# A change to a kernel

A Trainium2 kernel in raw Bass. Each change is traced through the code before it is run; then its result is given, and at the end why.

## The inputs

From the reference program:

~~~python
D_MODEL = 1024
BATCH = 1
SEQ = 256
DEPTH = 2
GRID_W = 64
CTX_LEN = 256
QBLK = 128
ROPE_THETA = 10000.0
EPS = 1e-6
POOL_GROUPS = 4
POOL_CH = 64
POOL_DIM = POOL_GROUPS * POOL_CH
POOL_WINDOWS = (2, 4, 8, 16)
HEAD_DIM = 64
GQA_HEADS = 12
GQA_KV_HEADS = 4
GQA_GROUP = GQA_HEADS // GQA_KV_HEADS
GQA_Q_DIM = GQA_HEADS * HEAD_DIM
GQA_KV_DIM = GQA_KV_HEADS * HEAD_DIM
L0_IN = POOL_DIM + GQA_Q_DIM + 2 * GQA_KV_DIM
L0_MIX = POOL_DIM + GQA_Q_DIM
MLA_HEADS = 8
MLA_NOPE = 64
MLA_ROPE = 32
MLA_QK = MLA_NOPE + MLA_ROPE
MLA_V = 64
MLA_Q_LORA = 384
MLA_KV_LORA = 256
NA_HEADS = 8
NA_HEAD_DIM = 64
NA_DIM = NA_HEADS * NA_HEAD_DIM
NA_ROWS = 8
NA_COLS = 16
L1_IN = MLA_Q_LORA + MLA_KV_LORA + MLA_ROPE + 3 * NA_DIM
L1_MIX = MLA_HEADS * MLA_V + NA_DIM
FFN_DIM = -(-8 * D_MODEL // (3 * 256)) * 256
D_MIX = D_MODEL
GLA_HEADS = 4
GLA_DK = 64
GLA_DV = 128
GLA_QK = GLA_HEADS * GLA_DK
GLA_WIDTH = GLA_HEADS * GLA_DV
GLA_LOWRANK = 16
GLA_TAU = 16.0
GLA_CHUNK = 64
def setup_inputs(seed=0):
    out = dict(first_inputs(seed))
    for name, value in second_inputs(seed + 1).items():
        if name != "x":
            out[name + "_2"] = value
    return out
def setup_inputs(seed=0):
    import zlib
    import numpy as np
    out = dict(_drawn_inputs(seed))
    spreads = {}
    factors = {'l0_norm_mix': 2.675,
     'l0_pool_scale': 2.695,
     'l0_q_gain': 8.0,
     'l0_k_gain': 8.0,
     'l1_norm_mix': 7.551,
     'l1_mla_q_a_gain': 8.0,
     'l1_mla_kv_a_gain': 6.71,
     'l1_mla_q_gain': 8.0,
     'l1_mla_k_gain': 8.0,
     'l1_na_q_gain': 8.0,
     'l1_na_k_gain': 8.0,
     'l1_na_rpb': 8.0,
     'norm1_w_2': 4.784,
     'gla_a_b_2': 4.927,
     'gla_norm_w_2': 8.0,
     'conv_b_2': 30.759,
     'ssd_norm_w_2': 31.259,
     'norm2_w_2': 3.755,
     'final_norm_w_2': 8.113,
     'd_skip_2': 8.0}
    for name, (base, spread) in spreads.items():
        noise = np.random.default_rng([zlib.crc32(name.encode()), seed]).standard_normal(out[name].shape)
        drawn = base * np.exp(spread * noise) if base else spread * noise
        out[name] = jnp.asarray(drawn.astype(out[name].dtype))
    for name, factor in factors.items():
        out[name] = (out[name] * factor).astype(out[name].dtype)
    return out
~~~

## The kernel

This version passes the check below. Parts that the changes do not touch are left out, as marked.

~~~python
import itertools
from contextlib import ExitStack
import numpy as np
import concourse.bass as bass
from concourse import mybir
F32 = mybir.dt.float32
BF16 = mybir.dt.bfloat16
I32 = mybir.dt.int32
ALU = mybir.AluOpType
ACT = mybir.ActivationFunctionType
AX = mybir.AxisListType
D, T, PB = 1024, 256, 128
KD = D // PB
EPS = 1e-6
WC = 384
SLOT, SLOTS = KD * WC, 4
# ... lines 17 to 29 left out
ROWW = 2560
COLS, _at = {}, 0
for _n, _w in (("cond", KD * 3), ("ada_b", 4 * 48), ("n_mix", 4 * KD), ("n_ffn", 4 * KD), ("qa", 3),
# ... lines 33 to 39 left out
SQ = ("ident", "tri", "trig", "blkg", "negm", "ones", "iota", "fold")
def chunks(n):
    return [(a, min(WC, n - a)) for a in range(0, n, WC)]
class Signal:
    def __init__(self, nc, ctx, name):
        self.sem = ctx.enter_context(nc.semaphore(name))
        self.base = 0
    def at(self, n):
        return self.base + n
# ... lines 49 to 52 left out
class Signals:
    def __init__(self, sig):
# ... lines 55 to 82 left out
        self.ada_kept = sig("ada_kept")
        self.ada_cols = sig("ada_cols")
        self.ada_out = sig("ada_out")
# ... lines 86 to 88 left out
class MixSignals:
    def __init__(self, sig):
        self.al_turned, self.al_kept = sig("alpha_turned"), sig("alpha_kept")
        self.la_product, self.la_made, self.softplus = sig("decay_product"), sig("decay_sum"), sig("decay_softplus")
        self.la_final, self.cums, self.decays = sig("decay_log"), sig("decay_cums"), sig("chunk_decays")
# ... lines 94 to 108 left out
    def done(self):
        for s, n in ((self.al_turned, 1), (self.al_kept, 1), (self.la_product, 1), (self.la_made, 1), (self.softplus, 1),
                     (self.la_final, 1), (self.cums, 1), (self.decays, 1), (self.decays_kept, 1), (self.bb_kept, 1),
# ... lines 112 to 122 left out
        self.sem = ctx.enter_context(nc.semaphore(name))
# ... lines 124 to 132 left out
def build(nc, ctx, d, out):
    def sb(name, shape, dt=F32):
        return ctx.enter_context(nc.sbuf_tensor(name, shape, dt))
    X, XC = sb("x_sb", [PB, 2, D]), sb("ctx_sb", [PB, 2, D])
# ... lines 137 to 140 left out
    AUX = sb("aux", [PB, 4096])
    EX = sb("extra", [PB, 5120])
    Pb, PT = sb("probs", [PB, 2, 512]), sb("probs_turned", [PB, 2, 512])
    QT, KT = sb("q_turned", [PB, 2, 256]), sb("k_turned", [PB, 2, 512])
    GB = sb("gate_rows", [PB, D])
    ADA = sb("modulations", [PB, 4, 48, 3])
# ... lines 147 to 149 left out
    CS = sb("silu_cond", [PB, KD, 32])
    SQT = sb("square_consts", [PB, len(SQ), PB])
# ... lines 152 to 154 left out
    SM = sb("small", [PB, 256])
    Z16 = sb("zeros_bf16", [PB, 512], BF16)
    PS = ctx.enter_context(nc.psum_tensor("ps", [PB, 8, 512], F32))
    ident, tri, trig, blkg, negm, ones, iota, fold = (SQT[:, i, :] for i in range(len(SQ)))
    def col(name, i=0, n=1):
        a = COLS[name][0] + i
        return COL[:, a:a + n]
# ... lines 162 to 174 left out
    S = Signals(sig)
    M = MixSignals(sig)
    plan = []
    def planned(name, n, first=0):
        plan.extend((name, first + i) for i in range(n))
    planned("ada", 6)
    planned("l0_w_in", len(chunks(1536)))
    planned("ada", 10, 6)
    planned("l0_w_out", len(chunks(D)))
    planned("ada", 3, 16)
    planned("l0_ffn", F0 // PB)
    planned("l0_ffn", F0 // PB)
    planned("ada", 3, 19)
    planned("l1_w_in", len(chunks(L1N)))
    planned("ada", 12, 22)
    planned("l1_uq", 2)
    planned("l1_ukv", 3)
    planned("ada", 7, 34)
    planned("l1_w_out", len(chunks(D)))
# ... lines 194 to 202 stand in the diff
        s = n % SLOTS
        w = min(PART, src.shape[1])
        sp.dma_start(RING[:, s, 0:w], src[:, 0:w]).then_inc(front_in[s].sem, 16)
    def load_back(sp, src, n):
        s = n % SLOTS
        w = src.shape[1]
# ... lines 209 to 259 left out
    with nc.Block() as block:
        @block.sync
        def _(sp):
            sp.dma_start(COL[:, :], d["cols"]).then_inc(first_in.sem, 16)
            sp.dma_start(SQT[:, :, :], d["squares"]).then_inc(first_in.sem, 16)
            for n in range(SLOTS):
                load_front(sp, d["ada"][n], n)
                load_back(sp, d["ada"][n], n)
            sp.wait_ge(first_in.sem, 32)
        @block.scalar
        def _(act):
            act.wait_ge(first_in.sem, 32)
            act.wait_ge(cond_cleared.sem, 1)
            act_step(act, act.activation(CS[:, :, 0:3], col("cond", 0, 3 * KD).rearrange("p (a b) -> p a b", b=3),
                                         ACT.Silu))
        @block.vector
        def _(dve):
            dve.memset(CS[:, :, :], 0.0).then_inc(cond_cleared.sem, 1)
# ... lines 278 to 282 left out
    per = WC // PB
    adar = KT[:, :, 0:WC]
    gate_row = GB[:, :]
    strips = PB // 32
    ada = ADA[:, :, :, :].rearrange("p l t c -> p (l t) c")
    def ada_products(pe, n, between=None, ahead=None):
        a = place.n
        def rows(i):
            arrived(pe, a + i)
            if i >= 2:
                pe.wait_ge(S.ada_kept.sem, S.ada_kept.at(i - 1))
            for turn_ in range(KD // strips):
                for j in range(strips):
                    k = turn_ * strips + j
                    mm = pe.matmul(PS[32 * j:32 * (j + 1), 5 + i % 2, 0:WC], CS[:, k, :],
                                   RING[:, (a + i) % SLOTS, k * WC:(k + 1) * WC],
                                   start=(turn_ == 0), stop=(turn_ == KD // strips - 1))
            mm.then_inc(S.ada_rows.sem, 1)
        rows(0)
        for i in range(n):
            if i + 1 < n:
                rows(i + 1)
# ... lines 305 to 308 left out
            pe.wait_ge(S.ada_kept.sem, S.ada_kept.at(i + 1))
            if i >= 1:
                pe.wait_ge(S.ada_out.sem, S.ada_out.at(i))
            for m in range(per):
                t = pe.matmul(PS[:, 7, 4 * m:4 * m + 3], adar[:, i % 2, m * PB:(m + 1) * PB], fold[:, 0:3],
                              start=True, stop=True)
            t.then_inc(S.ada_cols.sem, 1)
    def keep_rows(act, i):
        act.wait_ge(S.ada_rows.sem, S.ada_rows.at(i + 1))
        if i >= 2:
            act.wait_ge(S.ada_cols.sem, S.ada_cols.at(i - 1))
        release(act)
        act.activation(adar[:, i % 2, :], PS[:, 5 + i % 2, 0:WC], ACT.Copy).then_inc(S.ada_kept.sem, 1)
    def keep_cols(act, i):
        c = plan[place.n + i][1]
        act.wait_ge(S.ada_cols.sem, S.ada_cols.at(i + 1))
        act.activation(ada[:, c * per:(c + 1) * per, :],
                       PS[:, 7, 0:4 * per].rearrange("p (m c) -> p m c", c=4)[:, :, 0:3],
                       ACT.Copy).then_inc(S.ada_out.sem, 1)
# ... lines 328 to 330 left out
    def ada_bias(dve, n):
        c = plan[place.n][1]
        o = ada[:, c * per:(c + n) * per, :]
        dve.wait_ge(S.ada_out.sem, S.ada_out.at(n))
        return dve.tensor_tensor(o, o, col("ada_b", c * per, n * per).unsqueeze(2).broadcast_to([PB, n * per, 3]), ALU.add)
    def ada_done(n):
        place.n += n
        for s in (S.ada_rows, S.ada_kept, S.ada_cols, S.ada_out):
# ... lines 339 to 353 left out
    def gate_products(pe, gates):
        for g, (dst, layer, part, c) in enumerate(gates):
            for k in range(KD):
                mm = pe.matmul(PS[:, 2 * g + k // 4, k % 4 * PB:(k % 4 + 1) * PB],
                               ADA[:, layer, part * KD + k, c:c + 1].broadcast_to([PB, PB]), ident,
                               start=True, stop=True)
            mm.then_inc(S.gate_made.sem, 1)
    def keep_gate(act, g, gates):
        act.wait_ge(S.gate_made.sem, S.gate_made.at(g + 1))
        act.activation(gates[g][0], PS[:, 2 * g:2 * g + 2, :].rearrange("p a n -> p (a n)"),
                       ACT.Copy).then_inc(S.gate_kept.sem, 1)
    def modulate(streams, norm, rows=None, batch=0, gates=(), own=False, begin=(), loads=()):
        bank = lambda k: (k + 2 * len(gates)) % 5
        nb = 2 * len(streams)
        xs = [st[0][:, b, :] for st in streams for b in range(2)]
        r, ss, u = (SM[:, a:a + nb] for a in (16, 8, 20))
        with nc.Block() as block:
            feed_batch(block, batch)
            @block.scalar
            def _(act):
                for to, at, sem in begin:
                    act.dma_start(to, d[at]).then_inc(sem.sem, 16)
                for to, at in loads:
                    act.dma_start(to, at).then_inc(const_in.sem, 16)
                if rows is not None:
                    act.dma_start(ROW[:, :], d["rows"][rows].partition_broadcast(PB)).then_inc(rows_in.sem, 16)
                early = batch - 3 if begin else 0
# ... lines 381 to 387 left out
                for i in range(early, min(early + 2, batch)):
# ... lines 389 to 392 left out
                for b in range(0, nb, 2):
                    act.activation(XN[:, b, :], xs[b], ACT.Copy, scale=SM[:, 16 + b:17 + b]).then_inc(S.ready.sem, 1)
                for g in range(len(gates)):
                    keep_gate(act, g, gates)
                if begin:
                    for i in range(early + 2, batch):
                        ada_copies(act, i)
                else:
                    for i in range(batch):
                        keep_cols(act, i)
                        if i + 2 < batch:
                            keep_rows(act, i + 2)
                if rows is not None:
                    act.wait_ge(rows_in.sem, rows_in.at(16))
            @block.tensor
            def _(pe):
                turns = iter(range(KD))
                def turn_some(n):
                    for k in itertools.islice(turns, n):
# ... lines 412 to 414 left out
                        if k < 5 and bank(k) < 2 * len(gates):
# ... lines 416 to 421 left out
                if batch:
                    ada_products(pe, batch, between=lambda: gate_products(pe, gates), ahead=lambda: turn_some(5))
                else:
                    gate_products(pe, gates)
                turn_some(KD)
            @block.vector
            def _(dve):
                if begin:
                    dve.wait_ge(x_in.sem, 32)
                for b in range(1, nb, 2):
                    dve_step(dve, dve.tensor_tensor(XN[:, b, :], xs[b], xs[b], ALU.mult))
                    dve_step(dve, dve.reduce_sum(SM[:, 8 + b:9 + b], XN[:, b, :], AX.X))
# ... lines 434 to 439 left out
                if own:
                    dve_step(dve, ada_bias(dve, batch))
                for s, (_, layer, part, c) in enumerate(streams):
                    dve_step(dve, dve.scalar_tensor_tensor(
                        out=MA[:, s, :], in0=ADA[:, layer, (part + 1) * KD:(part + 2) * KD, c], scalar=1.0,
                        in1=norm, op0=ALU.add, op1=ALU.mult))
                for k in range(KD):
                    dve.wait_ge(S.turned.sem, S.turned.at(k + 1))
                    for s, (_, layer, part, c) in enumerate(streams):
                        o = slice(s * 256, s * 256 + 256)
                        kept = dve.tensor_scalar(HT[:, k, o], PS[:, bank(k), o], MA[:, s, k:k + 1],
                                                 ADA[:, layer, part * KD + k, c:c + 1], ALU.mult, ALU.add)
                    kept.then_inc(S.ht_kept.sem, 1)
                if batch and not own:
                    ada_bias(dve, batch)
# ... lines 455 to 458 left out
        S.gate_made.done(len(gates))
        S.gate_kept.done(len(gates))
        ada_done(batch)
        S.hop_a.done(1)
        S.hop_b.done(1)
        if rows is not None:
# ... lines 465 to 482 left out
    def linear(src, kt, n, blocks, store, cols_major=0, beside=None):
        a = place.n
        ch = chunks(n)
        more = cols_major // WC
        jobs = [(i, c0, w, b) for i, (c0, w) in enumerate(ch) for b in blocks(c0)]
        tiles = [(len(ch) + i, m) for i in range(more) for m in range(WC // PB)]
        total = len(jobs) + len(tiles)
        with nc.Block() as block:
# ... lines 491 to 498 left out
            def _(pe):
# ... lines 500 to 509 left out
                for q, (i, m) in enumerate(tiles):
# ... lines 511 to 515 left out
                    for k in range(kt):
                        mm = pe.matmul(PS[:, q % 8, 0:T], RING[:, slot, k * WC + m * PB:k * WC + (m + 1) * PB],
# ... lines 518 to 520 left out
            def _(dve):
# ... lines 522 to 526 left out
                for q, (i, m) in enumerate(tiles):
                    q += len(jobs)
                    dve.wait_ge(S.made.sem, S.made.at(q + 1))
                    if m == WC // PB - 1:
# ... lines 531 to 535 left out
    def projected_by(nb, gates, store, src=None):
        a, first = place.n, 2 * len(gates)
# ... lines 538 to 541 left out
        with nc.Block() as block:
# ... lines 543 to 546 left out
            def _(pe):
                gate_products(pe, gates)
# ... lines 549 to 568 left out
            def _(act):
                for g in range(len(gates)):
                    keep_gate(act, g, gates)
            @block.vector
            def _(dve):
# ... lines 574 to 576 left out
                dve.wait_ge(S.gate_kept.sem, S.gate_kept.at(len(gates)))
# ... lines 578 to 585 left out
        S.gate_made.done(len(gates))
        S.gate_kept.done(len(gates))
# ... lines 588 to 607 left out
    def cast_hi(act, which, j, n):
# ... lines 609 to 611 left out
        if which == 0:
            act.wait_ge(S.up_done.sem, n + S.up_done.at(1))
            act.activation(gu[parity(j)][0], RING[:, s, 0:2 * D], ACT.Copy).then_inc(S.hi_gu.sem, 1)
        else:
            act.wait_ge(S.down_done.sem, n + S.down_done.at(1))
            act.activation(split[parity(j)][2][0], RING[:, s, 2 * D:3 * D], ACT.Copy).then_inc(S.hi_d.sem, 1)
# ... lines 618 to 677 left out
    def ffn_parts(x, f, o, gates=None, gate=GB):
        a, n = place.n, f // PB * (NE if gates is not None else 1)
# ... lines 680 to 702 left out
        def silus(act):
            act.activation(h_hi, h, ACT.Copy).then_inc(S.hop_d.sem, 1)
# ... lines 705 to 718 left out
        def gating(dve):
# ... lines 720 to 726 left out
            if gates is None:
# ... lines 728 to 738 left out
            else:
                fc = f // PB
                def steps(e, j, c, more=2):
                    gate_of(dve, j, c, hid, T, gates[:, bass.ds(e, 1), :].rearrange("p o t -> p (o t)"))
# ... lines 743 to 764 left out
    def cast_hi_loop(act, which, j, g, before):
# ... lines 766 to 770 left out
        if which == 0:
            act.wait_ge(S.up_done.sem, n + S.up_done.at(1))
            act.activation(gu[parity(j)][0], RING[:, s, 0:2 * D], ACT.Copy).then_inc(S.hi_gu.sem, 1)
        else:
            act.wait_ge(S.down_done.sem, n + S.down_done.at(1))
            act.activation(split[parity(j)][2][0], RING[:, s, 2 * D:3 * D], ACT.Copy).then_inc(S.hi_d.sem, 1)
# ... lines 777 to 794 left out
    def moe_parts(he_hi, he_lo, put_t, fc):
# ... lines 796 to 862 left out
        def gating(dve):
# ... lines 864 to 891 left out
            for b in range(2):
                for h in range(2):
                    t = AUX[:, (2 * b + h) * 512:(2 * b + h + 1) * 512]
                    dve_step(dve, dve.tensor_tensor(t, PS[:, 4 + 2 * b + h, :], GB[:, h * 512:(h + 1) * 512], ALU.mult))
                    xo = X[:, b, h * 512:(h + 1) * 512]
                    dve.tensor_tensor(xo, xo, t, ALU.add)
        return products, silus, gating
    def head_norm(jobs, batch=0, pool=None):
        at, spots = 0, []
# ... lines 901 to 906 left out
        with nc.Block() as block:
            if batch:
                feed_batch(block, batch)
                @block.tensor
                def _(pe):
                    if pool is not None:
                        pool[0](pe)
                    ada_products(pe, batch)
            @block.vector
            def _(dve):
                for i, (v, gain, tmp, post) in enumerate(jobs):
                    dve.wait_ge(S.hop_a.sem, S.hop_a.at(i + 1))
                    if v.shape[1] > 1:
                        dve_step(dve, dve.reduce_sum(ss[:, spots[i]], tmp[i % 2], AX.X))
# ... lines 921 to 934 left out
                if batch:
                    ada_bias(dve, batch)
            @block.scalar
            def _(act):
# ... lines 939 to 947 left out
                for c in range(batch):
                    ada_copies(act, c)
        S.hop_a.done(len(jobs))
        ada_done(batch)
# ... lines 952 to 968 left out
    def attention(pairs, steps, scale, turns, qk_of, v_of, pt_of, out_of, bias_of=None):
# ... lines 970 to 988 left out
        with nc.Block() as block:
# ... lines 990 to 1043 left out
            def _(dve):
                def top_of(t, i):
# ... lines 1046 to 1054 left out
                    dve_step(dve, dve.tensor_reduce(m, sc, AX.X, ALU.max))
# ... lines 1056 to 1077 left out
            def _(act):
                def keep_turn(slot):
                    for g in slots.get(slot, ()):
                        parts, to = groups[g]
                        act.wait_ge(S.kq_turned.sem, S.kq_turned.at(g + 1))
                        act.activation(to, PS[0:to.shape[0], 7, 0:to.shape[1]], ACT.Copy).then_inc(S.kq_kept.sem, 1)
# ... lines 1084 to 1094 left out
                def copy_p(t, i):
# ... lines 1096 to 1099 left out
                    act.activation(pt_of(p, s, i)[:, :, b, :],
                                   PS[:, 4 + i, 0:kb * PB].rearrange("p (j q) -> p j q", j=kb),
                                   ACT.Copy).then_inc(S.p_copied.sem, 1)
# ... lines 1103 to 1131 left out
    modulate([(X, 0, 0, 0), (XC, 0, 0, 1)], col("n_mix", 0, KD), rows=0, batch=6, own=True,
             begin=((X[:, :, :], "x", x_in), (XC[:, :, :], "ctx", x_in), (MKG[:, :], "mask_gla", const_in),
# ... lines 1134 to 1154 left out
    def pool_scales(dve):
        dve.wait_ge(S.made.sem, S.made.at(5))
        for k in range(2):
            dve.tensor_scalar(HT[:, k, :], PS[:, 4 - 4 * k, :], col("pool", k), None, ALU.mult)
    def pool_copies(act):
        for g in range(4):
            act.wait_ge(S.made.sem, S.made.at(g + 1))
            act.activation(dT[:, g, :], PS[0:64, g, :], ACT.Copy).then_inc(S.evacuated.sem, 1)
# ... lines 1163 to 1165 left out
    head_norm([(qk[b], gain, scr, (lambda dve, b=b: rope(dve, qk[b], b, 0, rot)) if b < 2 else None)
               for b in range(4)], batch=10, pool=(pool_products, pool_scales, pool_copies, pool_done))
# ... lines 1168 to 1184 left out
    def store_both(dve, ps, b, c0, w):
        g, x = (GB, X) if b < 2 else (EX, XC)
# ... lines 1187 to 1189 left out
    projected_by(4, [(gate_row, 0, 2, 0), (ctx_gate, 0, 2, 1)], store_both, HT)
    checkpoint(nc, "l0_mix", X)
    modulate([(X, 0, 3, 0), (XC, 0, 3, 1)], col("n_ffn", 0, KD), batch=3,
             gates=[(gate_row, 0, 5, 0), (ctx_gate, 0, 5, 1)])
    ffn(X, F0, 0)
    ffn(XC, F0, T, ctx_gate)
    checkpoint(nc, "l0", X)
    checkpoint(nc, "l0c", XC)
    p1 = P[:, :].rearrange("p (b n) -> p b n", b=4)
    modulate([(X, 1, 0, 0), (XC, 1, 0, 1)], col("n_mix", KD, KD), rows=1, batch=3, own=True,
             loads=((AUX[:, :], d["na_bias"]), (EX[:, 4608:5120], d["na_mask"])))
# ... lines 1201 to 1205 left out
    linear(ht, KD, L1N, lambda c0: range(4) if c0 + WC > CKV else range(2), keep(p1), beside=mask_bias)
# ... lines 1207 to 1212 left out
    head_norm([(nh(p1[:, b, CQ:CQ + 384], 384), None, two(384, 384), None) for b in range(2)]
# ... lines 1214 to 1216 left out
              + [(nh(p1[:, b, NK:NK + 512], 64), nh(row(1, "qk")[:, 512:1024], 64), two(64, 512), None)
                 for b in range(4)], batch=12)
    turn(lambda b: p1[:, b, CQ:CQ + 384], 3, 2, lambda k: cqT[:, k, :], lambda k: col("qa", k))
    turn(lambda b: p1[:, b, CKV:CKV + 256], 2, 4, lambda k: ckvT[:, k, :], lambda k: col("kva", k))
# ... lines 1221 to 1234 left out
    head_norm([(nh(q96[:, b, :], 96), nh(row(1, "mq"), 96), t96,
                (lambda dve, b=b: rope(dve, nh(q96[:, b, :], 96)[:, :, 64:96], b, 32, rot1))) for b in range(2)]
              + [(nh(k96[:, b, :], 96), nh(row(1, "mk"), 96), t96,
                  (lambda dve, b=b: rope(dve, nh(k96[:, b, :], 96)[:, :, 64:96], b, 32, rot1)) if b < 2 else None)
                 for b in range(4)], batch=7)
# ... lines 1240 to 1257 left out
    projected_by(2, [(gate_row, 1, 2, 0)], add_gated(X), mixT)
    checkpoint(nc, "l1_mix", X)
    modulate([(X, 1, 3, 0)], col("n_ffn", KD, KD), batch=3, gates=[(gate_row, 1, 5, 0)])
    ffn(X, F0, 0)
    checkpoint(nc, "l1", X)
# ... lines 1263 to 1267 left out
    la, bb, eb, enb, ex, qe, ke, kt = (AUX[:, i * 512:(i + 1) * 512].rearrange("p (b n) -> p b n", b=2)
# ... lines 1269 to 1271 left out
    st = EX[0:64, 3072:4608].rearrange("p (h c v) -> p h c v", h=4, c=3)
# ... lines 1273 to 1276 left out
    alT, aw = QT[0:16, 0, :], QT[0:16, 1, :]
    dec = SM[0:64, 200:216]
# ... lines 1279 to 1283 left out
    y, off = Pb, PT[:, 1, :]
    x8, dt, da, cum, ecum, el = (SM[:, 32 + 16 * i:48 + 16 * i].rearrange("p (b h) -> p b h", b=2) for i in range(6))
    arow, t8, t8b = SM[:, 150:158], SM[:, 160:176], SM[:, 176:192]
    t8v, t8bv = (v.rearrange("p (b h) -> p b h", b=2) for v in (t8, t8b))
    g_ss, g_r, g_u = (SM[:, 216 + 8 * i:224 + 8 * i] for i in range(3))
    y_ss, y_r, y_u = (SM[:, 240 + 2 * i:242 + 2 * i] for i in range(3))
# ... lines 1290 to 1322 stand in the diff
        dsk = row(2, "dskip").unsqueeze(2).broadcast_to([PB, 8, 64])
        cw = lambda c, k: col("conv_w", layer * 24 + c * 4 + k)
        with nc.Block() as block:
            feed_batch(block, batch)
            @block.tensor
            def _(pe):
                for b in range(2):
                    t = pe.transpose(PS[0:16, 0, b * PB:(b + 1) * PB], p2[:, b, GA:GA + 16], ident)
                t.then_inc(M.al_turned.sem, 1)
                pe.wait_ge(M.al_kept.sem, M.al_kept.at(1))
                pe.wait_ge(const_in.sem, 112 + 16 * layer)
                for b in range(2):
# ... lines 1335 to 1359 stand in the diff
                    t.then_inc(M.xb_turned.sem, 1)
                pe.wait_ge(M.la_made.sem, M.la_made.at(1))
                pe.transpose(PS[:, 1, 0:PB], XB[:, 4, 0:PB], ident).then_inc(M.xb_turned.sem, 1)
                pe.wait_ge(M.qk_scaled.sem, M.qk_scaled.at(1))
                for h in range(4):
                    if h == 0:
# ... lines 1366 to 1377 left out
                for u in range(4):
                    if u < 2:
                        pe.wait_ge(M.xh_kept.sem, M.xh_kept.at(u + 1))
                    else:
                        pe.wait_ge(M.seg_kept.sem, M.seg_kept.at(u - 1))
                    b, g = u // 2, u % 2
                    for h in range(4):
# ... lines 1385 to 1391 stand in the diff
                    pe.wait_ge(M.qk_kept.sem, M.qk_kept.at(h + 1))
                    mm = pe.matmul(PS[:, 1 - u // 4, u % 4 * PB:(u % 4 + 1) * PB],
                                   qkT[:, h, T + b * PB:T + (b + 1) * PB], qkT[:, h, b * PB:(b + 1) * PB],
# ... lines 1395 to 1401 stand in the diff
                        pe.wait_ge(M.st_made.sem, M.st_made.at(4))
                    elif h == 0:
                        pe.wait_ge(M.qk_kept.sem, M.qk_kept.at(4))
                    elif h == 3:
                        pe.wait_ge(M.seg_kept.sem, M.seg_kept.at(3))
# ... lines 1407 to 1417 left out
                                       XB[r, 5, b * PB:(b + 1) * PB], start=True, stop=True)
                mm.then_inc(M.cb_made.sem, 1)
                pe.wait_ge(M.att_made.sem, M.att_made.at(2))
                pe.wait_ge(M.xdt2_made.sem, M.xdt2_made.at(1))
                for g in range(2):
# ... lines 1423 to 1429 stand in the diff
                        o = PS[:, 2 + b, h * PB:(h + 1) * PB]
                        mm = pe.matmul(o, att[:, 2 * h + b, :], p2[:, b, GV + h * PB:GV + (h + 1) * PB], start=True,
                                       stop=True)
                        for r in range(2):
                            c = 2 * b + r
                            if c == 0:
                                continue
# ... lines 1437 to 1444 stand in the diff
                        mm = pe.matmul(PS[:, 4 + b, h * 64:(h + 1) * 64], W[:, 2 * b + h // 4, h % 4, :],
                                       xdt[:, b, h * 64:(h + 1) * 64], start=True, stop=True)
                mm.then_inc(M.y_made.sem, 1)
                pe.wait_ge(M.ss_kept.sem, M.ss_kept.at(1))
                for g in range(2):
# ... lines 1450 to 1458 stand in the diff
                dve_step(dve, dve.memset(att[:, :, :], 0.0))
                dve.wait_ge(M.al_turned.sem, M.al_turned.at(1))
                dve.tensor_copy(alT, PS[0:16, 0, 0:T]).then_inc(M.al_kept.sem, 1)
                dve.tensor_tensor(x8, p2[:, :, SDT:SDT + 8], row(2, "dtb").unsqueeze(1).broadcast_to([PB, 2, 8]),
                                  ALU.add).then_inc(M.x8_made.sem, 1)
# ... lines 1464 to 1474 left out
                dve.tensor_tensor(la[:, :, :], PS[:, 1, :].rearrange("p (b n) -> p b n", b=2), ab,
# ... lines 1476 to 1479 left out
                dve.scalar_tensor_tensor(out=la[:, :, :], in0=la[:, :, :], scalar=0.0, in1=enb[:, :, :], op0=ALU.min,
# ... lines 1481 to 1520 left out
                    for i in range(4):
                        cp = dve.copy_predicated(att[:, 4 * u + i, :], MKG[:, :], PS[:, 1 - u, i * PB:(i + 1) * PB])
                    cp.then_inc(M.att_made.sem, 1)
                for h in range(4):
                    dve.wait_ge(M.st_made.sem, M.st_made.at(4 + h + 1))
# ... lines 1526 to 1532 stand in the diff
                    ins.then_inc(M.st_kept.sem, 1)
                dve.wait_ge(M.cb_made.sem, M.cb_made.at(1))
                for b in range(2):
                    dve.wait_ge(M.seg_exp.sem, M.seg_exp.at(2 * b + 2))
                    for g in range(2):
# ... lines 1538 to 1544 left out
                for b in range(2):
                    dve.wait_ge(M.out_squared.sem, M.out_squared.at(b + 1))
                    dve_step(dve, dve.reduce_sum(g_ss[:, 4 * b:4 * b + 4], sc4[b].rearrange("p (h v) -> p h v", h=4), AX.X))
# ... lines 1548 to 1574 left out
                ada_bias(dve, batch)
            @block.scalar
            def _(act):
# ... lines 1578 to 1580 left out
                act.wait_ge(M.x8_made.sem, M.x8_made.at(1))
                act_step(act, act.activation(t8v, x8, ACT.Abs))
                act_step(act, act.activation(t8, t8, ACT.Exp, scale=-1.0))
                act.wait_ge(M.la_made.sem, M.la_made.at(1))
                act_step(act, act.activation(bb[:, :, :], la[:, :, :], ACT.Abs))
                act_step(act, act.activation(eb[:, :, :], bb[:, :, :], ACT.Exp, scale=-1.0))
# ... lines 1587 to 1598 stand in the diff
                act.wait_ge(M.ex_made.sem, M.ex_made.at(1))
                act.activation(ex[:, :, :], ex[:, :, :], ACT.Exp).then_inc(M.exps.sem, 1)
                act.wait_ge(M.decays.sem, M.decays.at(1))
                act.activation(dec, PS[0:64, 0, 256:272], ACT.Exp).then_inc(M.decays_kept.sem, 1)
                for b in range(2):
                    act.wait_ge(M.xb_turned.sem, M.xb_turned.at(b + 1))
                    act.activation(xh[:, b, :], PS[:, 5 + b, :], ACT.Copy).then_inc(M.xh_kept.sem, 1)
                act.wait_ge(M.xb_turned.sem, M.xb_turned.at(3))
                act.activation(btok, PS[:, 1, 0:PB], ACT.Copy).then_inc(M.xh_kept.sem, 1)
                act.wait_ge(M.cum_kept.sem, M.cum_kept.at(1))
                act.activation(ecum, cum, ACT.Exp)
                act.activation(el, el, ACT.Exp).then_inc(M.el_made.sem, 1)
                for h in range(4):
                    act.wait_ge(M.qk_turned.sem, M.qk_turned.at(h + 1))
                    act.activation(qkT[:, h, :], PS[0:64, (0, 2, 3, 4)[h], :], ACT.Copy).then_inc(M.qk_kept.sem, 1)
# ... lines 1614 to 1645 stand in the diff
                dve.memset(U[:, :, 0:3], 0.0)
        def store2(dve, ps, b, c0, w):
            if b is None:
# ... lines 1649 to 1658 stand in the diff
            continue
        lg, ix, h1, h2, gates, sel, pos = (SM[:, 32 + 16 * i:48 + 16 * i].rearrange("p (b e) -> p b e", b=2)
                                           for i in range(7))
        m1, i1, m2, i2, pd = (SM[:, 144 + 2 * i:146 + 2 * i] for i in range(5))
        most = SM[0:1, 156:157]
        bc = lambda v: v.unsqueeze(2).broadcast_to([PB, 2, NE])
# ... lines 1665 to 1671 left out
        with nc.Block() as block:
            @block.tensor
            def _(pe):
                for b in range(2):
                    for k in range(KD):
                        mm = pe.matmul(PS[:, 0, b * NE:(b + 1) * NE], HT[:, k, b * PB:(b + 1) * PB],
                                       col("router", k * NE, NE), start=(k == 0), stop=(k == KD - 1))
# ... lines 1679 to 1691 left out
            def _(dve):
# ... lines 1693 to 1696 left out
                for m, i, hot in ((m1, i1, h1), (m2, i2, h2)):
                    step(dve.tensor_reduce(m, lg, AX.X, ALU.max))
                    step(dve.tensor_tensor(ix, lg, bc(m), ALU.is_lt))
                    step(dve.scalar_tensor_tensor(out=ix, in0=ix, scalar=100.0, in1=it, op0=ALU.mult, op1=ALU.add))
                    step(dve.tensor_reduce(i, ix, AX.X, ALU.min))
# ... lines 1702 to 1713 left out
                step(dve.tensor_tensor(gates, h1, h2, ALU.add))
                dve.wait_ge(S.made.sem, S.made.at(2))
                step(dve.tensor_scalar(pos, PS[:, 0, 0:2 * NE].rearrange("p (b e) -> p b e", b=2), -1.0, None, ALU.add))
                step(dve.tensor_reduce(most, PS[0:1, 0, 2 * NE:3 * NE], AX.X, ALU.max))
                dve.tensor_copy(COUNT[0:1, 0:1], most)
                for e in range(NE):
                    for b in range(2):
                        dve.tensor_scalar(pick[:, b, e, :], iota, pos[:, b, e:e + 1], sel[:, b, e:e + 1],
                                          ALU.is_equal, ALU.mult)
                        dve.tensor_scalar(put[:, b, e, :], iota, pos[:, b, e:e + 1], gates[:, b, e:e + 1],
                                          ALU.is_equal, ALU.mult)
            @block.scalar
            def _(act):
                act.wait_ge(S.turned.sem, S.turned.at(1))
                for b in range(2):
                    act.activation(XN[:, b, :], PS[:, 4 + 2 * b:6 + 2 * b, :].rearrange("p a n -> p (a n)"), ACT.Copy)
# ... lines 1730 to 1734 left out
        with nc.Block() as block:
            @block.tensor
            def _(pe):
# ... lines 1738 to 1752 left out
                for e in range(NE):
                    for b in range(2):
                        mm = pe.matmul(PS[:, e // 2, e % 2 * T + b * PB:e % 2 * T + (b + 1) * PB],
                                       gates[:, b, e:e + 1].broadcast_to([PB, PB]), ident, start=True, stop=True)
# ... lines 1757 to 1767 left out
            def _(act):
                act.wait_ge(S.turned.sem, S.turned.at(1))
                for i in range(4):
                    c = act.activation(putT[:, 2 * i:2 * i + 2, :].rearrange("p e t -> p (e t)"), PS[:, i, :], ACT.Copy)
                c.then_inc(S.ready.sem, 1)
                act.wait_ge(S.turned.sem, S.turned.at(2))
                for i in range(4):
                    act.activation(gate_all[:, 2 * i:2 * i + 2, :].rearrange("p e t -> p (e t)"), PS[:, i, :], ACT.Copy)
# ... lines 1776 to 1782 left out
        general = ffn_parts(X, F2, 0, gates=gate_all)
# ... lines 1784 to 1811 left out
        checkpoint(nc, "s1", X)
    with nc.Block() as block:
        @block.scalar
        def _(act):
            act.activation(XN[:, 0, :], X[:, 0, :], ACT.Square, accum_out=SM[:, 8:9]).then_inc(S.hop_a.sem, 1)
        @block.vector
        def _(dve):
            dve_step(dve, dve.tensor_tensor(XN[:, 1, :], X[:, 1, :], X[:, 1, :], ALU.mult))
            dve_step(dve, dve.reduce_sum(SM[:, 9:10], XN[:, 1, :], AX.X))
# ... lines 1821 to 1823 left out
            for b in range(2):
                dve.scalar_tensor_tensor(out=XN[:, b, :], in0=X[:, b, :], scalar=SM[:, 16 + b:17 + b],
# ... lines 1826 to 1834 left out
def packed(w, cols=None):
    k, n = w.shape
    kt = k // PB
    out = np.zeros((len(chunks(n)), PB, kt * WC), w.dtype)
# ... lines 1839 to 1868 left out
        for at, d in ((0, 32), (32, 16)):
# ... lines 1870 to 1883 left out
def laid_out(i):
# ... lines 1885 to 1890 left out
    a["ada"] = np.concatenate([packed(w) for w in ada_w])
# ... lines 1892 to 1913 left out
    a["gla_a_w"] = i["gla_a_w_2"]
# ... lines 1915 to 1917 left out
    n_mix = [columns(v) for v in (i["l0_norm_mix"], i["l1_norm_mix"], i["norm1_w_2"])]
    n_ffn = [columns(v) for v in (i["l0_norm_ffn"], i["l1_norm_ffn"], i["norm2_w_2"])]
    conv_w = i["conv_w_2"].reshape(2, 4, 6, PB).transpose(3, 0, 2, 1).reshape(PB, 48)
    a["cols"] = np.ascontiguousarray(np.concatenate(
        [cond, ada_b, *n_mix, *n_ffn, columns(i["l1_mla_q_a_gain"]), columns(i["l1_mla_kv_a_gain"]), conv_w,
         columns(i["conv_b_2"]), i["router_w_2"][0].reshape(KD, PB, NE).transpose(1, 0, 2).reshape(PB, KD * NE),
         columns(i["l0_pool_scale"])], 1))
    rows = np.zeros((4, ROWW), np.float32)
    def put(r, kind, name, v):
        at, w = ROWS[kind][name]
        rows[r, at:at + w] = v
# ... lines 1929 to 1937 left out
    a["rows"] = rows
# ... lines 1939 to 1949 left out
~~~

## The check

Each version is built for the chip and then run in the instruction-level simulator with its race detector on. The run must end, and the outputs must be finite and agree with the reference within bounds. A version can fail by a data race, a semaphore race, a deadlock, NaN or inf, wrong values, a read of memory that it has not written, or a refusal by the build. The simulator fills memory that was never written with NaN and refuses most reads of bytes that still belong to an earlier tile. The race detector takes semaphore waits and drains, with what follows from them, as order. Queue order serves between TensorE's matmuls and transposes, except in the row-tile case below; on another engine it does not order a compute instruction's write after an earlier compute instruction's read, whatever the distance. It also counts as data races, when nothing orders them, two engines on one PSUM bank and 32-partition quadrant, reads included; two matmuls from different row tiles of one tiling mode into one bank and quadrant; and two Pool instructions in which different Q7 cores both read or both write the same 16 partitions, the cores being counted from each operand's start partition. A wait on an engine's compute instruction covers its earlier compute instructions. Most reads of SBUF or PSUM bytes last written under another tensor's name are refused, padding included.

## Change 1, to the kernel above

~~~diff
--- before.py
+++ after.py
@@ -194,9 +194,12 @@
     planned("ada", 3, 41)
     planned("l1_ffn", F0 // PB)
     for layer in range(2):
+        planned("ada", 4, 44 + 12 * layer)
         planned(f"w_in{layer}", len(chunks(L2N)) + 2)
-        planned("ada", 10, 44 + 10 * layer)
+        planned("ada", 4, 48 + 12 * layer)
         planned(f"w_out{layer}", len(chunks(D)))
+        if layer == 0:
+            planned("ada", 4, 52)
         planned("ffn2" if layer == 0 else "moe", F2 // PB * (1 if layer == 0 else NE))
     place = Place()
     def load_front(sp, src, n):
@@ -1290,33 +1293,33 @@
     mixv = XN[:, 0:2, :]
     sc4 = [AUX[:, i * 512:(i + 1) * 512] for i in range(2)]
     h8 = lambda v: v.rearrange("p (h w) -> p h w", h=8)
-    one_bank = PS[:, 7, :]
+    ada_bank = lambda i: PS[:, (7, 6, 7, 0)[i], :]
     def ada_row(pe, i):
         arrived(pe, place.n + i)
-        if i >= 1:
-            pe.wait_ge(S.ada_out.sem, S.ada_out.at(i))
         for turn_ in range(KD // strips):
             for j in range(strips):
                 k = turn_ * strips + j
-                mm = pe.matmul(one_bank[32 * j:32 * (j + 1), 0:WC], CS[:, k, :],
+                mm = pe.matmul(ada_bank(i)[32 * j:32 * (j + 1), 0:WC], CS[:, k, :],
                                RING[:, (place.n + i) % SLOTS, k * WC:(k + 1) * WC],
                                start=(turn_ == 0), stop=(turn_ == KD // strips - 1))
         mm.then_inc(S.ada_rows.sem, 1)
     def ada_turn(pe, i):
         pe.wait_ge(S.ada_kept.sem, S.ada_kept.at(i + 1))
         for m in range(per):
-            t = pe.matmul(one_bank[:, WC + 4 * m:WC + 4 * m + 3], adar[:, i % 2, m * PB:(m + 1) * PB], fold[:, 0:3],
+            t = pe.matmul(ada_bank(i)[:, WC + 4 * m:WC + 4 * m + 3], adar[:, i % 2, m * PB:(m + 1) * PB], fold[:, 0:3],
                           start=True, stop=True)
         t.then_inc(S.ada_cols.sem, 1)
     def ada_row_kept(act, i):
         act.wait_ge(S.ada_rows.sem, S.ada_rows.at(i + 1))
+        if i >= 2:
+            act.wait_ge(S.ada_cols.sem, S.ada_cols.at(i - 1))
         release(act)
-        act.activation(adar[:, i % 2, :], one_bank[:, 0:WC], ACT.Copy).then_inc(S.ada_kept.sem, 1)
+        act.activation(adar[:, i % 2, :], ada_bank(i)[:, 0:WC], ACT.Copy).then_inc(S.ada_kept.sem, 1)
     def ada_cols_kept(act, i):
         c = plan[place.n + i][1]
         act.wait_ge(S.ada_cols.sem, S.ada_cols.at(i + 1))
         act.activation(ada[:, c * per:(c + 1) * per, :],
-                       one_bank[:, WC:WC + 4 * per].rearrange("p (m c) -> p m c", c=4)[:, :, 0:3],
+                       ada_bank(i)[:, WC:WC + 4 * per].rearrange("p (m c) -> p m c", c=4)[:, :, 0:3],
                        ACT.Copy).then_inc(S.ada_out.sem, 1)
     def scan_mixer(layer, batch):
         gn = row(2, "gn").unsqueeze(1).broadcast_to([PB, 4, PB])
@@ -1335,25 +1338,27 @@
                     mm = pe.matmul(PS[:, 1, b * T:(b + 1) * T], alT[:, b * PB:(b + 1) * PB], aw, start=True, stop=True)
                 mm.then_inc(M.la_product.sem, 1)
                 ada_row(pe, 0)
+                ada_row(pe, 1)
                 ada_turn(pe, 0)
+                ada_turn(pe, 1)
                 pe.wait_ge(M.la_final.sem, M.la_final.at(1))
                 for b in range(2):
                     pe.matmul(PS[:, 2, b * T:(b + 1) * T], trig, la[:, b, :], start=True, stop=True)
                 for b in range(2):
                     mm = pe.matmul(PS[:, 3, b * T:(b + 1) * T], blkg, la[:, b, :], start=True, stop=True)
                 mm.then_inc(M.cums.sem, 1)
-                for c in range(4):
-                    o = c % 2 * 64
-                    for h in range(4):
-                        mm = pe.matmul(PS[0:64, 0, 256 + c * 4 + h:257 + c * 4 + h], la[:, c // 2, h * 64:(h + 1) * 64],
-                                       blkg[:, o:o + 1], start=True, stop=True)
-                mm.then_inc(M.decays.sem, 1)
                 pe.wait_ge(M.da_made.sem, M.da_made.at(1))
                 for b in range(2):
                     pe.matmul(PS[:, 4, b * 8:(b + 1) * 8], tri, da[:, b, :], start=True, stop=True)
                     mm = pe.matmul(PS[:, 4, 16 + b * 8:16 + (b + 1) * 8], ones, da[:, b, :], start=True, stop=True)
                 mm.then_inc(M.cum_made.sem, 1)
+                for h in range(4):
+                    for b in range(2):
+                        mm = pe.matmul(PS[0:64, 0, 256 + 4 * h + 2 * b:258 + 4 * h + 2 * b], la[:, b, h * 64:(h + 1) * 64],
+                                       blkg[:, 0:PB:64], start=True, stop=True)
+                mm.then_inc(M.decays.sem, 1)
                 pe.wait_ge(M.xb_made.sem, M.xb_made.at(6))
+                pe.wait_ge(S.ada_out.sem, S.ada_out.at(2))
                 for b in range(2):
                     for c in range(4):
                         t = pe.transpose(PS[:, 5 + b, c * PB:(c + 1) * PB], XB[:, c, b * PB:(b + 1) * PB], ident)
@@ -1385,7 +1390,6 @@
                         mm = pe.matmul(PS[:, 5 + u % 2, h * PB:(h + 1) * PB],
                                        da[:, b, 4 * g + h:4 * g + h + 1].broadcast_to([PB, PB]), tri, start=True, stop=True)
                     mm.then_inc(M.seg_made.sem, 1)
-                ada_row(pe, 1)
                 pe.wait_ge(M.xh_kept.sem, M.xh_kept.at(3))
                 for u in range(8):
                     h, b = u // 2, u % 2
@@ -1395,7 +1399,6 @@
                                    start=True, stop=True)
                     if u % 4 == 3:
                         mm.then_inc(M.scored.sem, 1)
-                ada_turn(pe, 1)
                 pe.wait_ge(M.kt_scaled.sem, M.kt_scaled.at(1))
                 for odd, h in ((odd, h) for odd in range(2) for h in range(4)):
                     if odd and h == 0:
@@ -1423,7 +1426,6 @@
                     mm = pe.matmul(PS[g * 64:(g + 1) * 64, 0, 0:T], btok[:, g * 64:(g + 1) * 64],
                                    xdt2[:, g * T:(g + 1) * T], start=True, stop=True)
                 mm.then_inc(M.ss_made.sem, 1)
-                ada_row(pe, 2)
                 pe.wait_ge(M.st_kept.sem, M.st_kept.at(4))
                 for b in range(2):
                     for h in range(4):
@@ -1437,8 +1439,6 @@
                             mm = pe.matmul(o[r * 64:(r + 1) * 64, :], qkT[:, h, c * 64:(c + 1) * 64],
                                            st[:, h, c - 1, :], start=False, stop=True, skip_group_check=True)
                     mm.then_inc(M.out_made.sem, 1)
-                    ada_turn(pe, 2 + b)
-                    ada_row(pe, 3 + b)
                 for b in range(2):
                     pe.wait_ge(M.w_made.sem, M.w_made.at(b + 1))
                     for h in range(8):
@@ -1450,9 +1450,9 @@
                     r = slice(g * 64, (g + 1) * 64)
                     mm = pe.matmul(PS[:, 6 - 5 * g, 0:T], XB[r, 5, PB:2 * PB], SS[r, :], start=True, stop=True)
                 mm.then_inc(M.off_made.sem, 1)
-                ada_turn(pe, 4)
-                for i in range(5, batch):
+                for i in range(2, batch):
                     ada_row(pe, i)
+                for i in range(2, batch):
                     ada_turn(pe, i)
             @block.vector
             def _(dve):
@@ -1526,7 +1526,7 @@
                     dve_step(dve, dve.tensor_copy(st[:, h, 0, :], PS[0:64, 2 + h, 0:PB]))
                     for c in (1, 2):
                         ins = dve.scalar_tensor_tensor(
-                            out=st[:, h, c, :], in0=st[:, h, c - 1, :], scalar=dec[:, c * 4 + h:c * 4 + h + 1],
+                            out=st[:, h, c, :], in0=st[:, h, c - 1, :], scalar=dec[:, 4 * h + c:4 * h + c + 1],
                             in1=PS[0:64, 2 + h, c * PB:(c + 1) * PB], op0=ALU.mult, op1=ALU.add)
                         if c == 1:
                             dve_step(dve, ins)
@@ -1587,12 +1587,14 @@
                 act.activation(enb[:, :, :], eb[:, :, :], ACT.Ln, bias=ONEC).then_inc(M.softplus.sem, 1)
                 act.activation(t8b, t8, ACT.Ln, bias=ONEC).then_inc(M.dt_log.sem, 1)
                 ada_row_kept(act, 0)
+                ada_row_kept(act, 1)
                 for c in range(6):
                     act.wait_ge(M.conv_made.sem, M.conv_made.at(c + 1))
                     act.activation(XB[:, c, :], acc[:, c, :], ACT.Silu,
                                    bias=col("conv_b", layer * 6 + c)).then_inc(M.xb_made.sem, 1)
                     if c == 3:
                         ada_cols_kept(act, 0)
+                        ada_cols_kept(act, 1)
                 act.wait_ge(M.bb_kept.sem, M.bb_kept.at(1))
                 act.activation(eb[:, :, :], bb[:, :, :], ACT.Exp)
                 act.activation(enb[:, :, :], bb[:, :, :], ACT.Exp, scale=-1.0)
@@ -1614,32 +1616,25 @@
                 for u in range(4):
                     act.wait_ge(M.seg_kept.sem, M.seg_kept.at(u + 1))
                     act.activation(seg[:, u, :, :], seg[:, u, :, :], ACT.Exp).then_inc(M.seg_exp.sem, 1)
-                ada_row_kept(act, 1)
-                ada_cols_kept(act, 1)
-                ada_row_kept(act, 2)
                 for b in range(2):
                     act.wait_ge(M.out_made.sem, M.out_made.at(b + 1))
                     act.activation(sc4[b], PS[:, 2 + b, :], ACT.Square).then_inc(M.out_squared.sem, 1)
-                    ada_cols_kept(act, 2 + b)
-                    ada_row_kept(act, 3 + b)
-                ada_cols_kept(act, 4)
-                for i in range(5, batch - 2):
+                for i in range(2, batch):
                     ada_row_kept(act, i)
-                    ada_cols_kept(act, i)
                 act.wait_ge(M.y_gated.sem, M.y_gated.at(1))
                 for b in range(2):
                     ins = act.activation(off, y[:, b, :], ACT.Square, accum_out=y_ss[:, b:b + 1])
                     if b == 0:
                         act_step(act, ins)
                 ins.then_inc(M.y_squared.sem, 1)
-                for i in range(batch - 2, batch):
-                    ada_row_kept(act, i)
+                for i in range(2, batch):
                     ada_cols_kept(act, i)
         M.done()
         ada_done(batch)
     for layer in range(2):
         lay = 2 + layer
-        modulate([(X, lay, 0, 2)], col("n_mix", lay * KD, KD), rows=2 + layer, loads=((aw, d["gla_a_w"][layer]),))
+        modulate([(X, lay, 0, 2)], col("n_mix", lay * KD, KD), rows=2 + layer, batch=4,
+                 loads=((aw, d["gla_a_w"][layer]),))
         with nc.Block() as block:
             @block.vector
             def _(dve):
@@ -1649,10 +1644,11 @@
                 return dve.tensor_copy(U[:, c0, 3:259], ps)
             return dve.tensor_copy(p2[:, b, c0:c0 + w], ps)
         linear(ht, KD, L2N, lambda c0: range(2), store2, cols_major=CONV)
-        scan_mixer(layer, 10)
+        scan_mixer(layer, 4)
         projected_by(2, [(gate_row, lay, 2, 2)], add_gated(X))
         checkpoint(nc, f"s{layer}_mix", X)
-        modulate([(X, lay, 3, 2)], col("n_ffn", lay * KD, KD), gates=[(gate_row, lay, 5, 2)])
+        modulate([(X, lay, 3, 2)], col("n_ffn", lay * KD, KD), batch=4 * (1 - layer),
+                 gates=[(gate_row, lay, 5, 2)])
         if layer == 0:
             ffn(X, F2, 0)
             checkpoint(nc, "s0", X)
~~~

### Trace

1. The hunks in order.
 - Plan: the ada entries per mixer layer become 4, 4 and, for layer 0 only, 4 more.
 - Helpers: `one_bank` (bank 7) becomes `ada_bank(i)`, banks 7, 6, 7, 0. The `ada_out` wait leaves `ada_row`; an `ada_cols` wait enters `ada_row_kept`.
 - Early PE: rows and turns 0 and 1 come first, decays move behind `cum_made` in paired columns, and an `ada_out.at(2)` wait is new.
 - Middle PE: `ada_row`/`ada_turn` calls for 1 to 4 are removed. Late PE: rows 2, 3, then turns 2, 3.
 - DVE: the index is now `dec[:, 4*h+c]`.
 - ACT: the keeps are moved to match.
 - Calls: `modulate` gets batch 4 for the mix and `4 * (1 - layer)` for the FFN, and the scan gets 4.

2. Does every modulation chunk exist before use? `ADA` has 4*48 = 192 columns, three per chunk, so 64 chunks. Layer 0 plans 44-47, 48-51, 52-55; layer 1 plans 56-59, 60-63. That totals 64.
 Index 2 starts at column 96. Mix parts 0 and 1 are columns 96-111, chunks 32-37, done earlier. Gate part 2 ends at 119, chunk 39. FFN parts 3 and 4 are 120-135, chunks 40-45; 44-47 come from the mix `modulate`. Gate part 5 is 136-143, chunks 45-47.
 Index 3: mix columns 144-159 need chunks 48-53; 52 and 53 come from layer 0's FFN `modulate`. Its gate 160-167 needs up to chunk 55. FFN columns 168-191 need 56-63, finished by the scan. All present in time.

3. Do the calls consume the plan in its order? Layer 0: modulate 4, linear, scan 4, projection, modulate 4, FFN. Layer 1: modulate 4, linear, scan 4, projection, modulate 0, MoE. This matches the `planned` lines. FFN2 starts two entries later than before, slots being taken mod 4; the MoE start moves by 24 - 20 = 4 minus the 4 that layer 1 no longer has there. Corrected: old total is 20, new total is 12 + 8 = 20, so the MoE start is unchanged. The two `l0_ffn` runs start at 26 and 48, slots 2 and 0, so the FFN already runs from different even slots.

4. Can `modulate` with batch 4 and `own=False` collide with its own bias? `ada_bias` touches chunks 44-47, 52-55 or 56-59. The streams and gates of those calls read chunks 32-37, 40-47 and 48-53. No columns are common. For the mix call `gates` is empty, so `gate_products` runs no trip, as in the opening batch call. ACT keeps rows 0, 1, then columns i and rows i+2 up to 3. The stream banks are 0-4 and ada takes 5-7. Batch 0 takes the printed else branch.

5. Early scan section. Row 0 writes bank 7 and row 1 bank 6. Turn 0 waits `ada_kept` 1 and writes bank 7; ACT may then read bank 6 for row 1, a different bank. Turn 1 waits `ada_kept` 2 and writes bank 6, while `ada_cols_kept(0)` reads bank 7. Each column keep waits for its `ada_cols` count. No same-bank overlap occurs.

6. Is bank 6 free for `PS[:, 5 + b, ...]` with b=1? The wait `ada_out.at(2)` follows both ACT column reads, so yes. Could it deadlock? ACT issues both column keeps after XB chunk 3, needing `ada_cols` 2, which needs `ada_kept` 2. ACT supplies that after `dt_log`, whose inputs precede it. PE waits for `la_final` only after these turns, and ACT's softplus needs `la_made`, downstream of the already issued `la_product`. No circle in the printed lines.

7. Decays. Old column c used `la[:, c//2]` with `blkg` column 0 or 64. New: b=0 gives columns 4h and 4h+1 from `blkg` columns 0, 64; b=1 gives 4h+2, 4h+3. Last trip, h=3, b=1: columns 270 and 271, inside ACT's 256:272. The DVE reads 4h+c for c=1, 2. The mapping agrees. The strided moving operand steps along the free dimension; partitions come from dim 0, as the Trainium skill's SBUF page requires.
 Each output is a single start/stop product, so clearing bits in bank 0 loses no sum.

8. Can moving decays behind `da_made` hang? ACT waits for `decays` after `exps`. Before that it needs conv, `bb_kept` and `ex_made`; `cums` is issued before the `da_made` wait. The DVE lines that make `da` are left out; the printed ACT inputs to them (`dt_log`) precede the decay keep. The previous transpose in bank 0 was read before `al_kept`, which PE has waited for.

9. What went with the removed middle waits? Old `ada_turn(1)` waited for `ada_kept` 2, behind all of ACT's segment exponentials. The state products still wait explicitly: `qk_kept.at(4)`, `seg_kept.at(3)` for bank 5 and `st_made.at(4)`. Scores wait `xh_kept.at(3)` and per-head `qk_kept`. The later `ss` write to bank 0 waits `att_made.at(2)`. Bank 6 for `off` follows `w_made` 2, and the DVE waited `seg_exp` 4 for it. The bank and wait of the `cb` products stand in left-out lines; nothing printed shows a missing wait.

10. Rows 2 and 3. Row 2 writes bank 7; its last reader was `ada_cols_kept(0)`, covered by `ada_out.at(2)`. Row 3 writes bank 0; the `ss` products there were released by `ss_kept.at(1)`, waited before `off`. Outputs in banks 2, 3, y in 4, 5 and off in 6, 1 are disjoint from 7 and 0. Turn 2 waits `ada_kept` 3 and writes bank 7 while ACT may read bank 0; turn 3 waits `ada_kept` 4 before bank 0. ACT then reads columns from bank 7 while turn 3 runs in bank 0.

11. The two `adar` slots: row keep 2 overwrites slot 0 after `ada_cols` 1; row keep 3 overwrites slot 1 after `ada_cols` 2. Both PE reads are finished by then.

12. Does ACT waiting for late rows block the tail? After `out_squared` 2 it waits for `ada_rows` 3 and 4. PE reaches them after `st_kept`, `w_made` and `ss_kept`; the whole printed ACT tail increments none of these, so they come from elsewhere and need only `seg_exp` and the earlier increments. `y_gated` needs y and off, issued before rows 2, 3. Column keeps come last, and `ada_bias` waits for count 4. `release` is still called once per row.

13. Forecast: the riskiest new access is row 3 into bank 0, closed by `pe.wait_ge(M.ss_kept.sem, M.ss_kept.at(1))`, beside bank 6 closed by `ada_out.at(2)`. The remaining doubt is an unseen wait around `cb`, formerly backed by `ada_turn(1)`. A pass is expected.

Verdict before the run: it passes the check (chance of passing: 82 in 100).

### Result

The version passed the check. It also gave the right result on a Trainium2 chip.

## Why change 1 passed

A near version read memory that it had not written, or went out of bounds:

~~~text
RuntimeError: Attempt to read data for sbuf tensor modulations (id: 19) accessed memory that's uninitialized
~~~

From that version to this one:

~~~diff
--- before.py
+++ after.py
@@ -195,9 +195,10 @@
     planned("l1_ffn", F0 // PB)
     for layer in range(2):
-        planned("ada", 3, 44 + 10 * layer)
+        planned("ada", 4, 44 + 12 * layer)
         planned(f"w_in{layer}", len(chunks(L2N)) + 2)
-        planned("ada", 4, 47 + 10 * layer)
+        planned("ada", 4, 48 + 12 * layer)
         planned(f"w_out{layer}", len(chunks(D)))
-        planned("ada", 3, 51 + 10 * layer)
+        if layer == 0:
+            planned("ada", 4, 52)
         planned("ffn2" if layer == 0 else "moe", F2 // PB * (1 if layer == 0 else NE))
     place = Place()
@@ -1633,5 +1634,5 @@
     for layer in range(2):
         lay = 2 + layer
-        modulate([(X, lay, 0, 2)], col("n_mix", lay * KD, KD), rows=2 + layer, batch=3,
+        modulate([(X, lay, 0, 2)], col("n_mix", lay * KD, KD), rows=2 + layer, batch=4,
                  loads=((aw, d["gla_a_w"][layer]),))
         with nc.Block() as block:
@@ -1647,5 +1648,6 @@
         projected_by(2, [(gate_row, lay, 2, 2)], add_gated(X))
         checkpoint(nc, f"s{layer}_mix", X)
-        modulate([(X, lay, 3, 2)], col("n_ffn", lay * KD, KD), batch=3, gates=[(gate_row, lay, 5, 2)])
+        modulate([(X, lay, 3, 2)], col("n_ffn", lay * KD, KD), batch=4 * (1 - layer),
+                 gates=[(gate_row, lay, 5, 2)])
         if layer == 0:
             ffn(X, F2, 0)
~~~

The place most easily broken is chunk coverage of `ADA`. `modulate` without `own` adds the batch's bias only at its end, so its own reads need chunks kept and biased by earlier calls. That rule comes from the code.

Layer 1 of the loop (`lay` 3) reads parts 3 and 4 at columns 168-183, chunks 56-61, and gate part 5 at 184-191, chunks 61-63. Here `planned("ada", 4, 56)` and `planned("ada", 4, 60)` finish before that call, and `batch=4 * (1 - layer)` gives it no batch.

The near version planned 3, 4, 3, so layer 1 had 54-56, 57-60 and 61-63. Chunks 61-63 were produced inside the very `modulate` that reads them. The message names tensor `modulations` as uninitialized, which fits. The reader is likely `gate_products` or the `MA` computation at column 183; the message does not name it.

The bank changes hold too: `pe.wait_ge(S.ada_out.sem, S.ada_out.at(2))` frees banks 7 and 6, `ss_kept.at(1)` precedes row 3 in bank 0, and `ada_cols.at(i - 1)` guards each `adar` slot.

The trace in hindsight. Step 2 decided it: it recounts 64 chunks and places 56-63 before the layer 1 FFN `modulate`, the coverage that the near version lacks. Step 4 closes the late bias per call. Steps 8, 9 and 12 rest partly on left-out lines: the making of `da`, the bank and wait of the `cb` products, and what increments `ss_kept`. The pass settles those doubts for this order. Step 13 names row 3 into bank 0 as the riskiest access. That closes as it says, though the near run shows the chunk schedule was the more fragile place.

To carry over. When deferred modulation chunks are spread over several calls, convert every slice that each call without `own` reads, gates included, into chunk numbers, and check that an earlier call has kept and biased them.
